# A change to a kernel

A Trainium2 kernel in raw Bass. Each change is traced through the code before it is run; then its result is given, and at the end why.

## The inputs

From the reference program:

~~~python
D_MODEL = 1024
BATCH = 1
SEQ = 512
DEPTH = 2
MEM_LEN = 256
SB_HEADS = 8
SB_HEAD_DIM = 64
SB_WIDTH = SB_HEADS * SB_HEAD_DIM
SB_BLOCK = 128
GDN_HEADS = 4
GDN_HEAD_DIM = 128
GDN_WIDTH = GDN_HEADS * GDN_HEAD_DIM
GDN_CHUNK = 64
CONV_WIDTH = 4
MIX_WIDTH = SB_WIDTH + GDN_WIDTH
OFF_SB = 3 * SB_WIDTH
OFF_GQKV = OFF_SB + 3 * GDN_WIDTH
OFF_GZ = OFF_GQKV + GDN_WIDTH
OFF_GA = OFF_GZ + GDN_HEADS
N_IN = OFF_GA + GDN_HEADS
XATTN_HEADS = 4
XATTN_HEAD_DIM = D_MODEL // XATTN_HEADS
D_FF = 2816
RMS_EPS = 1e-6
L2_EPS = 1e-6
F32 = jnp.float32
HEAD_DIM = 64
D_MIX = D_MODEL
N_HEADS_FOX = D_MIX // (2 * HEAD_DIM)
N_HEADS_DIL = D_MIX // (2 * HEAD_DIM)
D_FOX = N_HEADS_FOX * HEAD_DIM
D_DIL = N_HEADS_DIL * HEAD_DIM
N_IN_2 = 4 * D_FOX + N_HEADS_FOX + 4 * D_DIL
PLE_DIM = 256
ROPE_THETA = 500000.0
ROPE_DIM = HEAD_DIM // 4
DILATED_PATTERNS = ((128, 1), (512, 4), (2048, 16))
BLOCK = 128
EPS = 1e-6
NEG = -1e30
FORGET_BIAS_INIT = 3.0
_drawn_inputs = setup_inputs
def setup_inputs(seed=0):
    out = dict(first_inputs(seed))
    for name, value in second_inputs(seed + 1).items():
        if name != "x":
            out[name + "_2"] = value
    return out
def setup_inputs(seed=0):
    import zlib
    import numpy as np
    out = dict(_drawn_inputs(seed))
    spreads = {}
    factors = {'ffn1_norm': 4.939,
     'sb_out_norm': 4.295,
     'gdn_out_norm': 6.884,
     'xattn_norm': 8.0,
     'mem_norm': 8.0,
     'ffn2_norm': 7.545,
     'final_norm': 3.119,
     'norm_g_2': 3.229,
     'b_f_2': 47.808,
     'qk_norm_g_2': 5.925,
     'ple_norm_g_2': 12.395}
    for name, (base, spread) in spreads.items():
        noise = np.random.default_rng([zlib.crc32(name.encode()), seed]).standard_normal(out[name].shape)
        drawn = base * np.exp(spread * noise) if base else spread * noise
        out[name] = jnp.asarray(drawn.astype(out[name].dtype))
    for name, factor in factors.items():
        out[name] = (out[name] * factor).astype(out[name].dtype)
    return out
~~~

## The kernel

This version passes the check below. Parts that the changes do not touch are left out, as marked.

~~~python
import numpy as np
import concourse.bass as bass
from concourse import mybir
F32 = mybir.dt.float32
F32R = mybir.dt.float32r
I32 = mybir.dt.int32
ALU = mybir.AluOpType
ACT = mybir.ActivationFunctionType
AX = mybir.AxisListType
P = 128
D = 1024
S = 512
M = 256
DEPTH = 2
# ... lines 15 to 40 left out
    at, off = {}, 0
    for name, n in parts:
        at[name] = (off, n)
# ... lines 44 to 57 left out
        at, n = CON[name]
# ... lines 59 to 68 left out
        at = CON["levels"][0] + n * HALF
        c[:, at:at + HALF] = (i // (2 * b) == j // (2 * b)) & (i // b % 2 == 1) & (j // b % 2 == 0)
    at = CON["levels"][0] + (LEVELS - 1) * HALF
# ... lines 72 to 90 left out
        at = CON["dilated"][0] + (TB - 1 - n) * P
# ... lines 92 to 95 left out
class Signal:
    def __init__(self, k, name, count):
        self.sem, self.base = k.semaphore(name), k.claim(name, count)
# ... lines 99 to 121 left out
class Kernel:
    RAWS, HIGHS, BANKS = 3, 2, 4
    PARTS = (4, 2)
    def __init__(self, nc, slabs):
        self.nc, self.slabs = nc, slabs
        self.top = -(-nc.sbuf_base // 64) * 64
        self.counts, self.semaphores = {}, {}
        self.order = []
# ... lines 130 to 133 left out
        raw = self.top
        self.raw = keep("slab_raw", [P, self.RAWS, SLAB])
        self.wl = self.at("slab_lo", [P, self.RAWS, SLAB], raw, F32R)
# ... lines 137 to 154 left out
        self.loaded = [nc.alloc_semaphore(f"slab_loaded_{j}") for j in range(self.RAWS)]
        self.hi_ready = nc.alloc_semaphore("slab_hi_ready")
        self.split_done = nc.alloc_semaphore("slab_split")
# ... lines 158 to 167 left out
        self.act_done = nc.alloc_semaphore("act_applied")
        self.hid_ready = nc.alloc_semaphore("hidden")
        self.hh_ready = nc.alloc_semaphore("hidden_hi")
        self.hl_ready = nc.alloc_semaphore("hidden_lo")
        self.gated = nc.alloc_semaphore("gated")
        self.params_in = nc.alloc_semaphore("params_in")
# ... lines 174 to 179 stand in the diff
        self.first_split = self.gated, self.claim("gated", parts)
    def semaphore(self, name):
        if name not in self.semaphores:
            self.semaphores[name] = self.nc.alloc_semaphore(name)
        return self.semaphores[name]
# ... lines 185 to 187 left out
    def clear(self):
        counting = [*self.loaded, self.hi_ready, self.split_done, self.slab_used, self.half_done,
# ... lines 190 to 196 left out
    def at(self, name, shape, offset, dt=F32):
# ... lines 198 to 204 left out
    def claim(self, what, n=1):
        at = self.counts.get(what, 0)
        self.counts[what] = at + n
        return at
    def c(self, name, lo=0, n=None):
        at, size = CON[name]
        return self.con[:, at + lo:at + lo + (size - lo if n is None else n)]
# ... lines 212 to 215 left out
    def first_load(self, sp, q):
        part, a, b = self.first_parts(0)[q]
        t = slice(a * 2 * P, b * 2 * P)
        sp.dma_start(self.raw[:, 0, t], self.slabs[self.order[0][0]][:, t]).then_inc(self.x_in[a], 16)
    def first_high(self, act, g, q):
# ... lines 221 to 223 left out
        self.nc.scalar.activation(self.wh[:, g, t], self.raw[:, g, t], ACT.Copy) \
            .then_inc(self.hi_ready if part is None else self.first_hi[0], 1)
    def first_low(self, dve, g, q):
        part, a, b = self.first_parts(g)[q]
        t = slice(a * 2 * P, b * 2 * P)
        dve.wait_ge(*((self.hi_ready, g + 1) if part is None else (self.first_hi[0], self.first_hi[1] + part + 1)))
        self.nc.vector.tensor_tensor(self.wl[:, g, t], self.raw[:, g, t], self.wh[:, g, t].bitcast(F32), ALU.subtract) \
            .then_inc(self.split_done if part is None else self.first_split[0], 1)
    def first_ready(self, pe, g, i):
        for part, a, b in self.first_parts(g):
            if i == a:
                pe.wait_ge(*((self.split_done, g + 1) if part is None else (self.first_split[0], self.first_split[1] + part + 1)))
    def load(self, sp, g):
        if g < len(self.order):
            at, w, *half = self.order[g]
            if g >= self.RAWS:
                sp.wait_ge(self.slab_used, g - self.RAWS + 1)
            to, of = self.raw[:, g % self.RAWS, 0:w], self.slabs[at][:, 0:w]
# ... lines 242 to 244 left out
            sp.dma_start(to, of).then_inc(self.loaded[g % self.RAWS], 16)
    def high(self, act, g):
        if g < len(self.order):
            w = self.order[g][1]
            act.wait_ge(self.loaded[g % self.RAWS], 16 * (g // self.RAWS + (g % self.RAWS > 0)))
            if g >= self.HIGHS:
                act.wait_ge(self.slab_used, g - self.HIGHS + 1)
            self.nc.scalar.activation(self.wh[:, g % self.HIGHS, 0:w], self.raw[:, g % self.RAWS, 0:w],
                                      ACT.Copy).then_inc(self.hi_ready, 1)
    def low(self, dve, g):
        if g < len(self.order):
            w = self.order[g][1]
            dve.wait_ge(self.hi_ready, g + 1)
# ... lines 258 to 263 stand in the diff
        dve.wait_ge(self.hi_ready, g + 1)
        ins = self.nc.vector.tensor_tensor(self.wl[:, g % self.RAWS, t], self.raw[:, g % self.RAWS, t],
                                           self.wh[:, g % self.HIGHS, t].bitcast(F32), ALU.subtract)
        if half:
            ins.then_inc(self.split_done, 1)
    def weights(self, g):
        return lambda at, n=P: (self.wh[:, g % self.HIGHS, at:at + n], self.wl[:, g % self.RAWS, at:at + n])
    def wide_weights(self, g, i):
        return tuple(a.rearrange("p (s k c) -> p k s c", s=2, k=KC // 2)[:, i]
                     for a in (self.wh[:, g % self.HIGHS, :], self.wl[:, g % self.RAWS, :]))
    def products(self, out, left, right, start, stop):
        for n, (a, c) in enumerate(((0, 0), (0, 1), (1, 0))):
# ... lines 276 to 310 left out
class NextX:
    ADDS = KC - 1
    def __init__(self, k, x, gain):
        self.k, self.x, self.gain = k, x, gain
        self.x0 = k.claim("x", KC) if x is not None else None
        self.sq0, self.add0 = k.claim("sq", KC), k.claim("adds", self.ADDS)
# ... lines 317 to 319 left out
    def high(self, act, c):
        k = self.k
        k.nc.scalar.activation(self.x[0][:, c, :], k.h[:, c, :], ACT.Copy, scale=self.gain[:, c:c + 1]) \
# ... lines 323 to 329 left out
    def scalar(self, act, c):
        if self.x is not None:
# ... lines 332 to 339 left out
    def add(self, dve, c):
        k, nc = self.k, self.k.nc
        if c >= 1:
# ... lines 343 to 345 left out
            nc.vector.tensor_tensor(k.sumsq[:], k.sumsq[:], k.sq[:, c % 2, :], ALU.add).then_inc(k.sums, 1)
    def vector(self, dve, c):
        if self.x is not None:
            self.low(dve, c)
        self.add(dve, c)
class Norm:
    def __init__(self, k, x, columns=False):
        self.k, self.x, self.columns = k, x, columns
        self.total0 = k.claim("total")
        self.log0 = k.claim("norm_steps", 2 if columns else 1)
        self.ready = k.claim("norms") + 1
# ... lines 357 to 400 left out
class FoldedX(NextX):
# ... lines 402 to 413 left out
    def vector(self, dve, c):
        super().vector(dve, c)
        if c >= 1:
# ... lines 417 to 419 left out
            self.k.nc.vector.tensor_tensor(self.sum2[:], self.sum2[:], self.sq2[:, c % 2, :], ALU.add) \
                .then_inc(self.added.sem, 1)
class FoldedNorm(Side):
    FIRST = 8
    def __init__(self, k, x):
        self.k, self.x = k, x
        self.total0 = k.claim("total")
        self.ready = k.claim("norms") + 1
        self.first, self.logs = k.sq[:, 0, :], k.sq[:, 1, :]
# ... lines 429 to 431 left out
    def norm_tensor(self, pe):
# ... lines 433 to 435 left out
        for n, total in enumerate((k.sumsq, self.x.sum2)):
# ... lines 437 to 441 left out
    def norm_scalar(self, act):
# ... lines 443 to 450 left out
        nc.scalar.activation(self.first, self.logs, ACT.Exp, scale=-0.5).then_inc(self.scaled.sem, 1)
        for n, a in enumerate((k.rstd, k.rcol)):
# ... lines 453 to 457 left out
    def norm_vector(self, dve):
# ... lines 459 to 462 left out
        for n, (a, logs) in enumerate(((k.rstd, self.logs), (k.rcol, self.col_logs[:]))):
            dve.wait_ge(*self.scaled.at(n + 6))
            nc.vector.tensor_tensor(a[:], a[:], logs, ALU.add).then_inc(self.made.sem, 1)
        dve.wait_ge(k.rstd_ready, self.ready)
    def vector(self, dve, s):
# ... lines 468 to 470 left out
        if 0 <= c < KC:
            k.nc.vector.scalar_tensor_tensor(out=k.h[:, c, :], in0=k.h[:, c, :], scalar=k.fin[:, c:c + 1],
                                             in1=self.first, op0=ALU.mult, op1=ALU.mult)
class Run:
    def __init__(self, slabs, at, width, moving, evac, kind="pair", extra=None, before=None):
        self.slabs, self.at, self.width, self.moving, self.evac = slabs, at, width, moving, evac
        self.kind, self.extra, self.before = kind, extra, before
# ... lines 478 to 480 left out
class Project(Stage):
    def __init__(self, k, runs, x=None, norm=None, sides=(), first=False):
        self.k, self.x, self.norm, self.sides, self.first = k, x, norm, list(sides), first
# ... lines 484 to 486 left out
        self.slabs = [(r, i) for r in runs for i in range(r.slabs)]
        self.g0 = k.claim("slab", len(self.slabs))
        self.jobs = []
        for s, (r, i) in enumerate(self.slabs):
            k.order.append((r.at + i - i % 2, r.width, i % 2) if r.kind == "wide" else (r.at + i, r.width))
# ... lines 492 to 494 left out
            elif r.kind == "wide":
                made = [*((k.half_done, k.claim("half") + 1) for n in range(r.moving[2] // P - 1)), ends] if i % 2 else []
            elif r.kind == "tokens" and r.moving[2] == M:
                made = [ends]
            else:
                made = [(k.half_done, k.claim("half") + 1), ends]
            self.jobs.append([Job(k.claim("job"), *m) for m in made])
        for r in runs:
            r.evac.claim(k)
# ... lines 504 to 516 left out
    def scalar(self, act):
        for s, (r, i) in enumerate(self.slabs):
            for side in self.sides:
                side.scalar(act, s)
            if s == 0 and self.norm is not None:
# ... lines 522 to 524 left out
            if (s or not self.first) and not (self.split_later and s == len(self.slabs) - 1):
# ... lines 526 to 528 left out
    def vector(self, dve):
        k = self.k
        for s, (r, i) in enumerate(self.slabs):
            for side in self.sides:
                side.vector(dve, s)
            for n, job in enumerate(self.jobs[s]):
                if s == 0 and n == 0 and self.norm is not None:
# ... lines 536 to 540 left out
            if (s or not self.first) and not (self.split_later and s == len(self.slabs) - 1):
# ... lines 542 to 544 left out
    def tensor(self, pe):
        k = self.k
        for s, (r, i) in enumerate(self.slabs):
            for side in self.sides:
                side.tensor(pe, s)
            early = self.first and s < len(k.PARTS)
            if not early:
                pe.wait_ge(k.split_done, self.g0 + s + 1)
            if r.before is not None:
# ... lines 554 to 557 left out
            fresh = self.x is not None and s == 0
# ... lines 559 to 568 left out
            if s == 0 and self.norm is not None and not self.first:
                self.norm.norm_tensor(pe)
    def pair(self, pe, r, s, fresh, early):
# ... lines 572 to 576 left out
        if fresh:
            for i in range(KC):
# ... lines 579 to 581 left out
                first, last = product(0, i), product(1, i)
        else:
            for i in range(KC):
                if early:
                    k.first_ready(pe, s, i)
                first = product(0, i)
# ... lines 588 to 591 left out
        first.then_inc(k.half_done, 1)
# ... lines 593 to 606 left out
    def wide(self, pe, r, s, i):
# ... lines 608 to 610 left out
        for tb, job in enumerate(jobs):
# ... lines 612 to 634 left out
    def gate(self, pe, r, s, fresh, i):
# ... lines 636 to 639 left out
        def plain(out, t):
# ... lines 641 to 649 left out
        if r.evac.last(i):
            gate(k.ps[:, jobs[0].bank, :]).then_inc(jobs[0].sem, 1)
            for half, (out, t) in enumerate(r.evac.halves(k, jobs)):
                mm = plain(out, t)
# ... lines 654 to 656 left out
        else:
            plain(k.ps[:, jobs[0].bank, :], slice(0, S)).then_inc(jobs[0].sem, 1)
            gate(k.ps[:, jobs[1].bank, :]).then_inc(jobs[1].sem, 1)
class Evacuation:
    def claim(self, k):
        pass
# ... lines 663 to 666 left out
class CopyOut(Evacuation):
    def __init__(self, dest, rows, cols=S, scale=None, then=None):
        self.dest, self.rows, self.cols, self.scale, self.then = dest, rows, cols, scale, then
    def scalar(self, k, act, jobs, n, i):
        if self.then is not None:
# ... lines 672 to 674 left out
    def vector(self, k, dve, jobs, n, i):
        to, of = self.dest[:, 2 * i + n, 0:self.cols], k.ps[:, jobs[n].bank, 0:self.cols]
        if self.scale is None:
# ... lines 678 to 687 left out
        to = self.dest[:, 2 * n:2 * n + 2, i * 2 * P:(i + 1) * 2 * P]
# ... lines 689 to 695 left out
        to = self.dest[:, n, i // 2 * S:(i // 2 + 1) * S]
        k.nc.vector.tensor_scalar(to, k.ps[:, jobs[n].bank, :], self.columns[:, n:n + 1], None, ALU.mult) \
            .then_inc(k.bank_free, 1)
class AddOut(Evacuation):
    def __init__(self, scale, next_x):
        self.scale, self.next_x = scale, next_x
    def chunk(self, jobs, n, i):
        return 2 * i + n if len(jobs) == 2 else i // 2
    def vector(self, k, dve, jobs, n, i):
        h = k.h[:, self.chunk(jobs, n, i), :]
        k.nc.vector.scalar_tensor_tensor(out=h, in0=k.ps[:, jobs[n].bank, :], scalar=self.scale, in1=h,
                                         op0=ALU.mult, op1=ALU.add).then_inc(k.bank_free, 1)
# ... lines 708 to 712 left out
class SwigluOut(Evacuation):
    def __init__(self, hh, hl, silu, hid):
        self.hh, self.hl, self.silu, self.hid = hh, hl, silu, hid
    def claim(self, k):
        self.n0 = k.claim("hidden", FC)
        self.a0 = k.claim("act", FC)
    def vector(self, k, dve, jobs, n, i):
        to = (self.silu, self.hid)[n][:, i % 2, :]
        k.nc.vector.tensor_tensor(to, k.ps[:, jobs[n].bank, :], k.rstd[:], ALU.mult).then_inc(k.bank_free, 1)
    def scalar(self, k, act, jobs, n, i):
# ... lines 723 to 726 left out
        else:
            act.wait_ge(k.hid_ready, self.n0 + i + 1)
            k.nc.scalar.activation(self.hh[:, i, :], self.hid[:, i % 2, :], ACT.Copy).then_inc(k.hh_ready, 1)
# ... lines 730 to 739 left out
class GateOut(Evacuation):
# ... lines 741 to 743 left out
    def claim(self, k):
        self.a0, self.g0 = k.claim("act", KC), k.claim("gated", KC)
        if self.next_x is None:
            self.half_ready = k.claim("half") + 1
            self.mixed0 = k.claim("gated", 2)
    def last(self, i):
        return self.next_x is None and i == KC - 1
# ... lines 751 to 761 left out
    def mix_half(self, k, dve, jobs, i, half):
# ... lines 763 to 766 left out
        k.nc.vector.tensor_tensor(h, h, a, ALU.add).then_inc(k.bank_free, 1)
    def scalar(self, k, act, jobs, n, i):
# ... lines 769 to 773 left out
        if self.next_x is not None:
            act.wait_ge(k.bank_free, jobs[1].n + 1)
            self.next_x.scalar(act, i)
    def finish(self, k, dve, jobs, n, i):
# ... lines 778 to 787 left out
        k.nc.vector.tensor_tensor(h, h, a, ALU.add).then_inc(k.bank_free, 1)
        if self.next_x is not None:
# ... lines 790 to 873 left out
    at, n = PAR1[name]
    return k.par1[:, l, at:at + n]
def par2(k, l, name):
    at, n = PAR2[name]
    return k.par2[:, l, at:at + n]
class HeadNorm(Side):
# ... lines 880 to 912 left out
    def scalar(self, act, s):
        nc, ps = self.k.nc, self.k.ps
        for p, t, a, job in self.turned(s, 3):
# ... lines 916 to 918 left out
            nc.scalar.activation(self.turn_hi[:], a, ACT.Copy).then_inc(self.turn_hi_ready.sem, 1)
        for p, a, job, is_q in self.due(s, 1):
# ... lines 921 to 927 left out
            nc.scalar.activation(self.sq_hi[:], self.buf(p), ACT.Copy).then_inc(self.hi_ready.sem, 1)
# ... lines 929 to 962 left out
    def by_cosine(self, dve, s):
        nc = self.k.nc
        for p, t, a, job in self.turned(s, 4):
# ... lines 966 to 968 left out
            nc.vector.tensor_tensor(a, a, self.sine(p, t), ALU.add).then_inc(self.done.sem, 1)
    def vector(self, dve, s):
# ... lines 971 to 981 left out
        for p, a, job, is_q in self.due(s, 2):
# ... lines 983 to 986 left out
            if job[3] is None:
                dve.wait_ge(*self.normed.at(p + 1))
                dve.sem_inc(self.done.sem, 1)
# ... lines 990 to 1088 left out
class SplitInput(Side):
    def __init__(self, k, src, hi, lo, buf, after):
        self.k, self.src, self.hi, self.lo, self.buf, self.after = k, src, hi, lo, buf, after
# ... lines 1092 to 1096 left out
    def scalar(self, act, s):
        if s == 1:
            act.wait_ge(*self.landed.at(16))
            self.k.nc.scalar.activation(self.hi[:], self.buf[:], ACT.Copy).then_inc(self.hi_ready.sem, 1)
# ... lines 1101 to 1108 left out
UNITS = TB * GD_HEADS
# ... lines 1110 to 1133 left out
class Mixer(Stage):
# ... lines 1135 to 1137 left out
        self.k, self.l, self.x, self.qk, self.v, self.raw, self.z, self.tokens = k, l, x, qk, v, raw, z, tokens
        self.memT, self.mem_gain = memT, gain
        at = hbm(STREAM1, l * SLABS1, "gdn")
# ... lines 1141 to 1155 left out
        self.ident, self.after = (k.at(f"sb_{n}", [P, P], k.sumsq_at + at, F32R) for n, at in (("identity", 0), ("after", 512)))
# ... lines 1157 to 1223 left out
        at = KEY_AT[c][TB - 1 - tb]
# ... lines 1225 to 1290 left out
    def tensor(self, pe):
# ... lines 1292 to 1295 left out
        def scores(p):
            order = ((0, 2), (1, 0), (0, 0), (1, 1), (0, 1), (1, 3), (0, 3), (1, 2))
# ... lines 1298 to 1345 left out
        def slab_ready(s):
            if s >= 1:
                pe.wait_ge(*self.banks_free.at(s))
            pe.wait_ge(k.split_done, self.g0 + s + 1)
# ... lines 1350 to 1364 left out
        pe.wait_ge(k.split_done, self.g0)
# ... lines 1366 to 1534 left out
    def tensor_scan(self, pe):
# ... lines 1536 to 1546 left out
        for c in range(TB):
            if c >= 1:
# ... lines 1549 to 1555 left out
                if c == 1:
                    pe.wait_ge(*self.mem_split.at(1))
                    pe.wait_ge(k.split_done, self.g0 + SB_HEADS + 1)
# ... lines 1559 to 1578 left out
    def scalar(self, act):
        k, nc, g = self.k, self.k.nc, self.gates
        raw, sc = self.raw, self.scores()
# ... lines 1582 to 1612 left out
        nc.scalar.activation(self.ident[:], k.c("ident"), ACT.Copy).then_inc(self.signs.sem, 1)
        nc.scalar.activation(self.after[:], k.c("cumul", 0, P), ACT.Copy, scale=-1e30).then_inc(self.signs.sem, 1)
# ... lines 1615 to 1619 left out
        for p in range(self.PAIRS):
# ... lines 1621 to 1630 left out
            nc.scalar.activation(self.prob[:, 0:3 * S], sc[:, 0:3 * S], ACT.Copy).then_inc(self.turned_copied.sem, 1)
# ... lines 1632 to 1641 left out
            if p >= 1:
                for c in range(4 * p - 4, 4 * p):
                    act.wait_ge(*self.conv_ready.at(c + 1))
                    nc.scalar.activation(raw[:, c, :], self.acc[c % 4], ACT.Silu).then_inc(self.conv_silu.sem, 1)
# ... lines 1646 to 1681 left out
        for c in range(TB):
            act.wait_ge(*self.w_ready.at(c + 1))
            nc.scalar.activation(self.of(self.kbg, c), self.bank(c), ACT.Copy).then_inc(self.w_copied.sem, 1)
# ... lines 1685 to 1703 left out
        to, col = (self.kend, g.kend) if part else (self.kbg, g.bg)
# ... lines 1705 to 1717 left out
    def vector(self, dve):
        k, nc, g = self.k, self.k.nc, self.gates
        raw, ps, sc = self.raw, self.k.ps, self.scores()
# ... lines 1721 to 1945 left out
    def vector_scan(self, dve):
# ... lines 1947 to 1951 left out
        for c in range(TB):
# ... lines 1953 to 1967 left out
            else:
# ... lines 1969 to 1974 left out
                nc.vector.tensor_tensor(then, then, self.bank(2 + c % 2), ALU.add).then_inc(self.state_ready.sem, 1)
# ... lines 1976 to 1981 left out
class GdnNorm(Side):
# ... lines 1983 to 1992 left out
    def scalar(self, act, s):
# ... lines 1994 to 2016 left out
        elif s == 5:
            for c in range(4):
                act.wait_ge(*self.gated.at(c + 1))
                nc.scalar.activation(self.x[0][:, 4 + c, :], self.y[:, c, :], ACT.Copy).then_inc(self.hi_ready.sem, 1)
        elif s == 4:
            act.wait_ge(*self.mixer.normed.at(12))
            for c in range(4):
                nc.scalar.activation(self.x[0][:, c, :], self.mixer.o[:, c, :], ACT.Copy).then_inc(self.mixer.hi_ready.sem, 1)
# ... lines 2025 to 2107 left out
class CrossAttend(Stage):
    TURNED = 6
    def __init__(self, k, slabs, x, queries, to, at, q, kt, v):
        self.k, self.x, self.queries, self.to, self.q, self.kt, self.v = k, x, queries, to, q, kt, v
# ... lines 2112 to 2114 left out
        self.jobs = [[Job(k.claim("job"), k.half_done, k.claim("half") + 1),
                      Job(k.claim("job"), k.slab_used, self.g0 + s + 1)] for s in range(2)]
# ... lines 2117 to 2122 left out
        self.mx, self.nm, self.sm, self.ri = (
            k.scratch(n, [P, B], at + 12288 + 32 * i)
            for i, n in enumerate(("row_max", "minus_row_max", "row_sum", "row_scale")))
# ... lines 2126 to 2144 left out
    def tensor(self, pe):
# ... lines 2146 to 2159 left out
        def slab(s):
            pe.wait_ge(k.split_done, self.g0 + s + 1)
            w = k.weights(self.g0 + s)
            for c, job in enumerate(self.jobs[s]):
# ... lines 2164 to 2213 left out
    def scalar(self, act):
# ... lines 2215 to 2221 left out
        def scale(u):
            act.wait_ge(*self.inv_ready.at(u + 1))
            nc.scalar.activation(self.weights(u), self.weights(u), ACT.Copy, scale=self.col(self.ri, u)) \
# ... lines 2225 to 2231 left out
        def copy_first(h):
# ... lines 2233 to 2235 left out
            nc.scalar.activation(self.pt[:, h % 2, 0, :], ps[:, self.TURNED, :], ACT.Copy) \
              .then_inc(self.pt_first.sem, 1)
        def high(h):
            for c in (2 * h, 2 * h + 1):
                act.wait_ge(*self.y_ready.at(c + 1))
                nc.scalar.activation(self.to[0][:, c, :], k.sq[:, c % 2, :], ACT.Copy).then_inc(self.hi_ready.sem, 1)
# ... lines 2242 to 2255 left out
    def vector(self, dve):
# ... lines 2257 to 2277 left out
        def queries(s):
            for n, job in enumerate(self.jobs[s]):
# ... lines 2280 to 2318 left out
class AttendPairs(Stage):
    TURNED = 4
    OUT = 6
    UNITS = 3
    BLOCKS = ((0, 1), (2,), (3,))
    WIDTH = (384, 384, 512)
    def __init__(self, k, before, heads, slab, gates, to, at, scores, bias, value, table, gate):
        self.k, self.to, self.scores, self.bias, self.value, self.table, self.gate = k, to, scores, bias, value, table, gate
        self.before, self.heads, self.gates, self.n, self.x = before, heads, gates, len(before.slabs), to
        before.split_later = True
# ... lines 2329 to 2331 left out
        k.order.append((slab, SLAB))
        self.g0 = k.claim("slab")
        self.jobs = [Job(k.claim("job"), k.half_done, k.claim("half") + 1),
                     Job(k.claim("job"), k.slab_used, self.g0 + 1)]
        for c, job in enumerate(self.jobs):
# ... lines 2337 to 2339 left out
        self.nm, self.sm, self.ri = (
            k.scratch(n, [P, 8], at + 24576 + 32 * i) for i, n in enumerate(("minus_row_max", "row_sum", "row_scale")))
# ... lines 2342 to 2371 left out
        at = 2 * sum(self.WIDTH[:n]) + c * self.WIDTH[n]
        return self.prob[:, at:at + self.WIDTH[n]]
    def blocks(self, u):
        at = 0
# ... lines 2376 to 2383 left out
    def tensor(self, pe):
        k, nc = self.k, self.k.nc
        units, pairs = HEADS2 * self.UNITS, HEADS2
        def score(u):
# ... lines 2388 to 2390 left out
            for i, (tb, at) in enumerate(self.blocks(u)):
# ... lines 2392 to 2437 left out
        pe.wait_ge(k.split_done, self.g0 + 1)
# ... lines 2439 to 2470 left out
    def scalar(self, act):
# ... lines 2472 to 2482 left out
        def keep(u):
# ... lines 2484 to 2486 left out
            if self.by_scalar(u):
                nc.scalar.activation(self.kept(u, 0), self.half(u, 0), ACT.Copy).then_inc(self.pt_a.sem, 1)
            nc.scalar.activation(self.kept(u, 1), self.half(u, 1), ACT.Copy).then_inc(self.pt_b.sem, 1)
        def high(p):
            act.wait_ge(*self.y_ready.at(p + 1))
            nc.scalar.activation(xh[:, p, :], y[:, p % 2, :], ACT.Copy).then_inc(self.hi_ready.sem, 1)
# ... lines 2493 to 2511 left out
    def vector(self, dve):
# ... lines 2513 to 2515 left out
        def top(u):
# ... lines 2517 to 2520 left out
            for c in range(2):
                for tb, at in self.blocks(u):
                    ins = nc.vector.tensor_tensor_reduce(self.weights(u, c)[:, at], self.bank(u, c)[:, at],
                                                         self.table(u // self.UNITS)[:, S - (tb + 1) * P:S],
                                                         -1.0, 3e38, ALU.add, ALU.min,
# ... lines 2526 to 2555 left out
        for side in self.before.sides:
            if side is not self.heads:
# ... lines 2558 to 2579 left out
class RopeTables(Side):
# ... lines 2581 to 2595 left out
    def vector(self, dve, s):
# ... lines 2597 to 2601 left out
        elif s == 1:
# ... lines 2603 to 2607 left out
            chain(nc.vector.tensor_scalar(turns[:], turns[:], self.MAGIC, None, ALU.add))
            chain(nc.vector.tensor_scalar(turns[:], turns[:], -self.MAGIC, None, ALU.add))
            for c in self.STEPS:
                chain(nc.vector.scalar_tensor_tensor(out=ang[:], in0=turns[:], scalar=-c, in1=ang[:],
                                                     op0=ALU.mult, op1=ALU.add))
# ... lines 2613 to 2616 left out
        elif s == 3:
# ... lines 2618 to 2620 left out
            nc.vector.tensor_scalar(cos, cos, -2.0, 1.0, ALU.mult, ALU.add).then_inc(self.done.sem, 1)
# ... lines 2622 to 2626 left out
class BiasTables:
# ... lines 2628 to 2633 left out
    def make(self, k, dve, chain):
# ... lines 2635 to 2637 left out
        for at in (0, 64):
            half = slice(at, at + 64)
            chain(nc.vector.tensor_tensor(self.pick[half], k.c("ident", at, HEADS2)[half],
                                          k.c("ident", at + 32, HEADS2)[half], ALU.add))
# ... lines 2642 to 2644 left out
class Ffn(Stage):
    HALF, BLOCK, COLS = FC // 2, KC // 2, S // 2
    NORM_AT = 5
    UNITS, LAST = 7, FC + KC
    A11, S1, S2, A12, S3, S4, A22 = range(UNITS)
    def __init__(self, k, name_at, x, gain, next_x, sides=(), first=False):
        self.k, self.x, self.gain, self.next_x, self.first = k, x, gain, next_x, first
# ... lines 2652 to 2659 stand in the diff
            for j in range(half * self.HALF, (half + 1) * self.HALF):
                self.add("plain" if j < self.plain else "seven", j, at_in + j, SLAB)
            for c in range(KC):
                self.add("deep", (c, half), at_out + 2 * c + half, FSLAB)
        self.sevens = [s for s, a in enumerate(self.slabs) if a.kind == "seven"]
        n = len(self.sevens)
        self.n0, self.a0, self.p0 = k.claim("hidden", FC), k.claim("act", FC), k.claim("plain_hidden", self.plain)
# ... lines 2667 to 2678 left out
        self.free = {dt: a[:, self.plain:].rearrange("p j n s -> p (j n) s") for dt, a in self.hid.items()}
# ... lines 2680 to 2682 left out
        self.fifths = k.at("fifth_product", [P, 2, self.COLS], k.xa_at + 6 * 2048)
    def add(self, kind, j, at, width):
        k, g = self.k, self.g0 + len(self.slabs)
        k.order.append((at, width))
        if kind == "plain":
            made = [(k.half_done, k.claim("half") + 1), (k.slab_used, g + 1)]
# ... lines 2689 to 2694 stand in the diff
        return self.sevens.index(s)
    def hidden(self, j, dt=F32R):
        n = j % self.HALF
        return tuple(self.spare[dt][:, 7 + 8 * i, :] if n == self.HALF - 1 else self.hid[dt][:, n, i, :] for i in range(2))
    def group(self, s):
        j = self.slabs[s].j
        return 2 if j == self.plain else (j // self.HALF + j + 1) % 2
    def raw_half(self, a, s, half):
        return a[:, self.slabs[s].g % self.k.RAWS, half * 2 * S:(half + 1) * 2 * S]
# ... lines 2704 to 2719 left out
    def parts(self, s, u, n):
        if u in (self.S2, self.S3, self.S4):
            i = (self.S2, self.S3, self.S4).index(u)
            t = slice(n * P, (n + 1) * P)
            return self.highs(s, 4 + i, 1)[:, t], self.sums(s, F32R)[:, i, t]
        c, half = {self.A11: (0, 0), self.S1: (1, 0), self.A12: (0, 1), self.A22: (1, 1)}[u]
        t = slice((2 * n + c) * P, (2 * n + c + 1) * P)
        return self.highs(s, 2 * half, 2)[:, t], self.raw_half(self.k.wl, s, half)[:, t]
# ... lines 2728 to 2734 left out
    def more(self, s):
        return s or not self.first
    def sync(self, sp):
        for s in range(len(self.slabs)):
            if s == self.LAST + 1:
                for side in self.sides:
# ... lines 2741 to 2746 stand in the diff
        k = self.k
        for s, slab in enumerate(self.slabs):
            for side in self.sides:
                side.tensor(pe, s)
            for job in slab.jobs:
                if job.n >= k.BANKS:
                    pe.wait_ge(k.bank_free, job.n - k.BANKS + 1)
            if slab.kind == "plain":
# ... lines 2755 to 2757 left out
            else:
                self.tensor_deep(pe, s)
    def tensor_plain(self, pe, s):
        k, slab = self.k, self.slabs[s]
        w, (xh, xl) = k.weights(slab.g), k.xa
# ... lines 2763 to 2768 stand in the diff
            for i in range(KC):
                if early:
                    k.first_ready(pe, s, i)
                elif i == self.NORM_AT:
                    self.norm.norm_tensor(pe)
                self.x.input_ready(pe, i)
                first, last = product(0, i), product(1, i)
        else:
            for i in range(KC):
                if early:
                    k.first_ready(pe, s, i)
                first = product(0, i)
# ... lines 2781 to 2784 left out
        first.then_inc(k.half_done, 1)
# ... lines 2786 to 2793 left out
    def tensor_seven(self, pe, s):
        k, n = self.k, self.nth(s)
        gate, up, third = self.banks(s)
        for u, out in enumerate((gate, third, up, gate, up, third, up)):
            if n == 0 and u == self.A11:
                pe.wait_ge(*self.x_lo.at(self.UNITS))
            if u == self.A11:
                pe.wait_ge(*self.unit_lo.at(2 * n + 1))
            elif u == self.S2:
                pe.wait_ge(*self.unit_lo.at(2 * n + 2))
            elif u == self.A12:
                pe.wait_ge(k.split_done, self.slabs[s].g + 1)
            if u == self.S2:
                pe.wait_ge(*self.seeded.at(n + 1))
            elif u == self.S3:
                pe.wait_ge(*self.joined.at(2 * n + 1))
            elif u == self.A22:
                pe.wait_ge(*self.joined.at(2 * n + 2))
            mm = self.tensor_unit(s, u, out, u < self.S2)
            mm.then_inc(self.part.sem if u < self.A22 else k.slab_used, 1)
    def tensor_deep(self, pe, s):
        k, slab = self.k, self.slabs[s]
        c, half = slab.j
        w = k.weights(slab.g)
        pe.wait_ge(k.split_done, slab.g + 1)
# ... lines 2819 to 2824 left out
    def scalar(self, act):
        k = self.k
        for s, slab in enumerate(self.slabs):
# ... lines 2828 to 2832 left out
            if now is not None and slab.kind == "plain":
                self.scalar_enter(act, s)
                continue
            if slab.kind == "plain":
                act.wait_ge(k.bank_free, slab.jobs[0].n + 1)
                a = self.hidden(slab.j, F32)[0]
                k.nc.scalar.activation(a, a, ACT.Silu).then_inc(k.act_done, 1)
# ... lines 2840 to 2845 stand in the diff
            self.scalar_x(act, s, 0)
            if slab.kind != "deep":
                if slab.kind == "plain":
                    act.wait_ge(k.hid_ready, self.p0 + slab.j + 1)
                else:
                    act.wait_ge(k.bank_free, slab.jobs[1].n + 1)
                k.nc.scalar.activation(self.hidden(slab.j)[0], self.hidden(slab.j, F32)[1], ACT.Copy).then_inc(k.hh_ready, 1)
# ... lines 2853 to 2856 left out
            if now is not None:
                self.scalar_seed(act, now)
            if ahead is not None:
                self.scalar_first(act, ahead)
            if now is not None:
                self.scalar_keep(act, now)
            if ahead is not None:
                self.scalar_sums(act, ahead)
            if now is not None:
                self.scalar_silu(act, now, 0)
                self.scalar_silu(act, now, 1)
    def scalar_enter(self, act, s):
        k, slab, now, ahead = self.k, self.slabs[s], s + 1, s + 2
# ... lines 2870 to 2879 left out
        k.nc.scalar.activation(self.hidden(slab.j)[0], product, ACT.Copy).then_inc(k.hh_ready, 1)
        self.scalar_silu(act, now, 0)
        self.scalar_silu(act, now, 1)
    def scalar_ready(self, act, s):
        k, g = self.k, self.slabs[s].g
        act.wait_ge(k.loaded[g % k.RAWS], 16 * (g // k.RAWS + (g % k.RAWS > 0)))
        act.wait_ge(k.slab_used, g - 1)
    def scalar_second(self, act, s):
        k = self.k
        k.nc.scalar.activation(self.highs(s, 2, 2), self.raw_half(k.raw, s, 1), ACT.Copy).then_inc(k.hi_ready, 1)
    def scalar_first(self, act, s):
        k = self.k
        act.wait_ge(*self.summed.at(4 * self.nth(s) + 2))
        k.nc.scalar.activation(self.highs(s, 0, 2), self.raw_half(k.raw, s, 0), ACT.Copy).then_inc(self.unit_hi.sem, 1)
    def scalar_sums(self, act, s):
        act.wait_ge(*self.summed.at(4 * self.nth(s) + 4))
        self.k.nc.scalar.activation(self.highs(s, 4, 3), self.sums(s, F32).rearrange("p n c -> p (n c)"), ACT.Copy) \
            .then_inc(self.unit_hi.sem, 1)
    def scalar_seed(self, act, s):
# ... lines 2899 to 2901 left out
        self.k.nc.scalar.activation(up, gate, ACT.Copy).then_inc(self.seeded.sem, 1)
    def scalar_keep(self, act, s):
        n = self.nth(s)
        act.wait_ge(*self.part.at(6 * n + 2))
        self.k.nc.scalar.activation(self.fifth(s), self.banks(s)[2], ACT.Copy).then_inc(self.kept.sem, 1)
# ... lines 2907 to 2910 left out
        to = self.hidden(self.slabs[s].j, F32)[0][:, half * self.COLS:(half + 1) * self.COLS]
        k.nc.scalar.activation(to, third if half else gate, ACT.Silu).then_inc(k.act_done if half else k.bank_free, 1)
    def scalar_x(self, act, s, part):
        made = {(0, 0): ((self.A11, 1),), (0, 1): ((self.A12, 2), (self.S4, 2)),
                (1, 0): ((self.S3, 3), (self.S1, 4)), (1, 1): ((self.S2, 5), (self.A22, 6))}
        for u, n in made.get((s - self.x_from, part), ()):
            act.wait_ge(*self.x_made.at(n))
            self.k.nc.scalar.activation(self.bh[:, u], self.bx[:, u], ACT.Copy).then_inc(self.x_hi.sem, 1)
    def vector(self, dve):
        k, nc = self.k, self.k.nc
        for s, slab in enumerate(self.slabs):
            now, ahead = self.seven(s + 1), self.seven(s + 2)
            for side in self.sides:
                side.vector(dve, s)
            if s == 0:
                self.norm.norm_vector(dve)
# ... lines 2927 to 2932 stand in the diff
                    nc.vector.tensor_tensor(to, k.ps[:, job.bank, :], k.rstd[:], ALU.mult).then_inc(k.bank_free, 1)
            elif slab.kind == "seven":
# ... lines 2935 to 2943 stand in the diff
                (hh, hl), (silu, product) = self.hidden(slab.j), self.hidden(slab.j, F32)
                if slab.kind == "plain":
                    dve.wait_ge(k.act_done, self.a0 + slab.j + 1)
                    dve.wait_ge(k.bank_free, slab.jobs[1].n + 1)
                    nc.vector.tensor_tensor(product, silu, product, ALU.mult).then_inc(k.hid_ready, 1)
                self.vector_x(dve, s, 1)
# ... lines 2950 to 2953 left out
            if now is not None:
                self.vector_join(dve, now, 0)
            if ahead is not None:
                self.vector_first(dve, ahead)
                self.vector_rests(dve, ahead)
            if now is not None:
                self.vector_join(dve, now, 1)
            if ahead is not None:
                self.vector_second(dve, ahead)
    def vector_enter(self, dve, s):
        k, slab, now, ahead = self.k, self.slabs[s], s + 1, s + 2
        (hh, hl), (silu, product) = self.hidden(slab.j), self.hidden(slab.j, F32)
        for job, to in zip(slab.jobs, (silu, product)):
# ... lines 2967 to 2979 left out
    def vector_add(self, dve, s):
        k, slab = self.k, self.slabs[s]
        h, job = k.h[:, slab.j[0], :], slab.jobs[0]
        dve.wait_ge(job.sem, job.value)
        k.nc.vector.scalar_tensor_tensor(out=h, in0=k.ps[:, job.bank, :], scalar=0.5, in1=h, op0=ALU.mult, op1=ALU.add) \
            .then_inc(k.bank_free, 1)
    def vector_hidden(self, dve, s):
        k, slab = self.k, self.slabs[s]
# ... lines 2988 to 2992 left out
    def vector_sums(self, dve, s):
        k, n, g = self.k, self.nth(s), self.slabs[s].g
        a11, a21 = self.raw_block(k.raw, s, 0, 0), self.raw_block(k.raw, s, 1, 0)
        a12, a22 = self.raw_block(k.raw, s, 0, 1), self.raw_block(k.raw, s, 1, 1)
        s2, s3, s4 = (self.sums(s, F32)[:, i, :].rearrange("p (k n) -> p k n", n=P) for i in range(3))
        dve.wait_ge(k.loaded[g % k.RAWS], 16 * (g // k.RAWS + (g % k.RAWS > 0)))
        dve.wait_ge(k.slab_used, g - 1)
        k.nc.vector.tensor_tensor(s3, a11, a21, ALU.subtract).then_inc(self.summed.sem, 1)
        k.nc.vector.tensor_tensor(a21, a21, a22, ALU.add).then_inc(self.summed.sem, 1)
# ... lines 3002 to 3005 left out
    def vector_first(self, dve, s):
        k = self.k
        dve.wait_ge(*self.unit_hi.at(2 * self.nth(s) + 1))
        k.nc.vector.tensor_tensor(self.raw_half(k.wl, s, 0), self.raw_half(k.raw, s, 0), self.highs(s, 0, 2).bitcast(F32),
# ... lines 3010 to 3014 left out
    def vector_second(self, dve, s):
        k = self.k
        dve.wait_ge(k.hi_ready, self.slabs[s].g + 1)
        k.nc.vector.tensor_tensor(self.raw_half(k.wl, s, 1), self.raw_half(k.raw, s, 1), self.highs(s, 2, 2).bitcast(F32),
                                  ALU.subtract).then_inc(k.split_done, 1)
    def vector_join(self, dve, s, second):
# ... lines 3021 to 3024 left out
        k.nc.vector.tensor_tensor(self.last_quarter(s) if second else third, up, self.fifth(s), ALU.add) \
            .then_inc(self.joined.sem, 1)
    def vector_x(self, dve, s, part):
        k, nc = self.k, self.k.nc
        b11, t1, t2, b21, t3, b22, t4 = (self.bx[:, u] for u in range(self.UNITS))
        at = s - self.x_from, part
        if at[0] == 0:
            self.vector_row(part)
        elif at == (1, 0):
            dve.wait_ge(*self.x_made.at(2))
            nc.vector.tensor_tensor(t3, b22, t1, ALU.subtract).then_inc(self.x_made.sem, 1)
            nc.vector.tensor_tensor(t1, t1, b11, ALU.subtract).then_inc(self.x_made.sem, 1)
        elif at == (1, 1):
            dve.wait_ge(*self.x_made.at(4))
# ... lines 3039 to 3046 stand in the diff
            nc.vector.tensor_tensor(self.bl[:, u], self.bx[:, u], self.bh[:, u].bitcast(F32), ALU.subtract) \
                .then_inc(self.x_lo.sem, 1)
    def vector_row(self, half):
        k = self.k
        first, step = ((self.A11, 1), (self.A12, 2))[half]
        for n in range(self.BLOCK):
            c = half * self.BLOCK + n
            ins = k.nc.vector.scalar_tensor_tensor(
                out=self.bx[:, first:first + step + 1:step, n, :], in0=k.h[:, c, :].rearrange("p (t s) -> p t s", t=2),
                scalar=self.gain[:, c:c + 1], in1=k.rstd[:].rearrange("p (t s) -> p t s", t=2), op0=ALU.mult, op1=ALU.mult)
        ins.then_inc(self.x_made.sem, 1)
class FirstLayer:
    def __init__(self, k, l, memT):
# ... lines 3060 to 3062 left out
        self.raw = k.scratch("gdn_qkv", [P, 12, S], 0)
# ... lines 3064 to 3077 left out
    def ffn(self, name, x, next_x, sides=(), first=False):
        return Ffn(self.k, (self.at(f"{name}_in"), self.at(f"{name}_out")), x, self.gain(f"{name}_norm"), next_x, sides, first)
# ... lines 3080 to 3084 left out
        at = self.at("sb_qk")
# ... lines 3086 to 3089 left out
    def mix(self):
        self.mixer = Mixer(self.k, self.l, self.a, self.qk, self.v, self.raw, self.z[:], self.ab, self.tokens,
# ... lines 3092 to 3113 left out
class SecondLayer:
# ... lines 3115 to 3149 left out
    def mix(self):
# ... lines 3151 to 3153 left out
        def scores(out, p, tb, c, first):
            qk, i = of(p, self.fox_qk, self.dil_qk)
            half = slice(64 * c, 64 * c + 64)
            return k.nc.tensor.matmul(out, qk[half, i, tb * P:(tb + 1) * P], qk[half, 4 + i, 0:(tb + 1) * P],
                                      start=first, stop=False, skip_group_check=True)
# ... lines 3159 to 3161 left out
        def add(out, left, right):
            return k.nc.tensor.matmul(out, left, right, start=False, stop=True, skip_group_check=True)
        def bias(out, p, n, c):
            if p < H // 2:
# ... lines 3166 to 3168 left out
                return add(out, pick.broadcast_to([64, P]), self.key_sum[half, at:at + wide])
# ... lines 3170 to 3185 left out
def build(nc, xT, memT, slabs, par1_in, par2_in, fin, con, pT, pos, out):
# ... lines 3187 to 3191 left out
    first = [FirstLayer(k, l, memT) for l in range(DEPTH)]
# ... lines 3193 to 3195 left out
    for l, layer in enumerate(first):
# ... lines 3197 to 3202 left out
        x = NextX(k, k.xa, first[l + 1].gain("ffn1_norm")) if l + 1 < DEPTH else FoldedX(k, k.xa, 49152)
# ... lines 3204 to 3206 left out
    for l, layer in enumerate(second):
# ... lines 3208 to 3233 left out
        at, n = table[name]
# ... lines 3235 to 3266 left out
    slabs = np.zeros((SLABS + 4, P, SLAB), np.float32)
    at = 0
# ... lines 3269 to 3287 left out
~~~

## The check

Each version is built for the chip and then run in the instruction-level simulator with its race detector on. The run must end, and the outputs must be finite and agree with the reference within bounds. A version can fail by a data race, a semaphore race, a deadlock, NaN or inf, wrong values, a read of memory that it has not written, or a refusal by the build. The simulator fills memory that was never written with NaN and refuses most reads of bytes that still belong to an earlier tile.

## Change 1, to the kernel above

~~~diff
--- before.py
+++ after.py
@@ -174,6 +174,8 @@
         self.const_in = nc.alloc_semaphore("constants_in")
         self.ones_set = nc.alloc_semaphore("ones_set")
         self.stored = nc.alloc_semaphore("stored")
+        self.negated = self.semaphore("slab_negated")
+        self.rest_landed = self.semaphore("slab_rest_landed")
         self.x_in = [nc.alloc_semaphore(f"x_in_{c}") for c in range(KC)]
         parts = sum(self.PARTS) - len(self.PARTS)
         self.first_hi = self.act_done, self.claim("act", parts)
@@ -258,6 +260,17 @@
             self.nc.vector.tensor_tensor(self.wl[:, g % self.RAWS, 0:w], self.raw[:, g % self.RAWS, 0:w],
                                          self.wh[:, g % self.HIGHS, 0:w].bitcast(F32), ALU.subtract) \
                 .then_inc(self.split_done, 1)
+    def negate(self, act, g):
+        w = self.order[g][1]
+        self.nc.scalar.activation(self.wl[:, g % self.RAWS, 0:w], self.raw[:, g % self.RAWS, 0:w], ACT.Copy, scale=-1.0) \
+            .then_inc(self.negated, 1)
+    def rest(self, pool, g, n):
+        at, w = self.order[g]
+        pool.wait_ge(self.negated, n + 1)
+        self.nc.gpsimd.dma_start(self.wl[:, g % self.RAWS, 0:w], self.slabs[at][:, 0:w], accum_op=ALU.add) \
+            .then_inc(self.rest_landed, 16)
+    def rest_ready(self, pe, n):
+        pe.wait_ge(self.rest_landed, 16 * (n + 1))
     def low_half(self, dve, g, half):
         w = self.order[g][1] // 2
         t = slice(half * w, (half + 1) * w)
@@ -2652,8 +2665,10 @@
         self.norm, self.sides = Norm(k, x), list(sides)
         for side in self.sides:
             side.of = self
+        self.plain, self.x_from = (5, 1) if first else (4, 0)
+        self.more_from = int(first)
+        self.rest0 = k.claim("rest", self.plain - 2 - self.more_from)
         at_in, at_out = name_at
-        self.plain, self.x_from = (6, 1) if first else (5, 0)
         self.slabs = []
         self.g0 = k.claim("slab", 2 * (self.HALF + KC))
         for half in range(2):
@@ -2689,6 +2704,9 @@
         else:
             made = [(k.slab_used, g + 1)] * (2 if kind == "seven" else 1)
         self.slabs.append(Slab(kind, j, g, [Job(k.claim("job"), *m) for m in made]))
+    def rest_of(self, s):
+        n = s - 2 - self.more_from
+        return self.rest0 + n if 0 <= n and s < self.plain else None
     def seven(self, s):
         return s if s < len(self.slabs) and self.slabs[s].kind == "seven" else None
     def nth(self, s):
@@ -2741,6 +2759,9 @@
                     side.sync(sp)
             self.k.load(sp, self.g0 + s + 3)
     def gpsimd(self, pool):
+        for s, slab in enumerate(self.slabs):
+            if self.rest_of(s) is not None:
+                self.k.rest(pool, slab.g, self.rest_of(s))
         for side in self.sides:
             side.gpsimd(pool)
     def tensor(self, pe):
@@ -2763,6 +2784,8 @@
         early = self.first and s < len(k.PARTS)
         if not early:
             pe.wait_ge(k.split_done, slab.g + 1)
+        if self.rest_of(s) is not None:
+            k.rest_ready(pe, self.rest_of(s))
         def product(c, i):
             return k.products(k.ps[:, slab.jobs[c].bank, :], w((i * 2 + c) * P), (xh[:, i, :], xl[:, i, :]), i == 0, i == KC - 1)
         if s == 0:
@@ -2840,6 +2863,8 @@
             if ahead is None:
                 if self.more(s):
                     k.high(act, slab.g + 2)
+                if self.rest_of(s + 2) is not None:
+                    k.negate(act, slab.g + 2)
             else:
                 self.scalar_ready(act, ahead)
                 self.scalar_second(act, ahead)
@@ -2927,6 +2952,8 @@
             if now is not None and slab.kind == "plain":
                 self.vector_enter(dve, s)
                 continue
+            if s > self.x_from:
+                self.vector_x(dve, s, 0)
             if slab.kind == "plain":
                 for job, to in zip(slab.jobs, self.hidden(slab.j, F32)):
                     dve.wait_ge(job.sem, job.value)
@@ -2935,9 +2962,12 @@
                 self.vector_hidden(dve, s)
             else:
                 self.vector_add(dve, s)
-            self.vector_x(dve, s, 0)
+            if s <= self.x_from:
+                self.vector_x(dve, s, 0)
             if ahead is not None:
                 self.vector_sums(dve, ahead)
+            elif self.rest_of(s + 2) is not None:
+                dve.sem_inc(k.split_done, 1)
             elif self.more(s):
                 k.low(dve, slab.g + 2)
             if slab.kind != "deep":
@@ -3039,8 +3069,8 @@
             nc.vector.tensor_tensor(t2, b22, t1, ALU.subtract).then_inc(self.x_made.sem, 1)
             dve.wait_ge(*self.x_made.at(5))
             nc.vector.tensor_tensor(t4, b21, t2, ALU.subtract).then_inc(self.x_made.sem, 1)
-        rest = {(2, 0): ((self.A11, 1), (self.S3, 4)), (2, 1): ((self.S1, 5), (self.S2, 6), (self.A12, 2)),
-                (3, 0): ((self.S4, 3), (self.A22, 7))}
+        rest = {(2, 0): ((self.A11, 1), (self.A12, 2), (self.S4, 3), (self.S3, 4)),
+                (2, 1): ((self.S1, 5), (self.S2, 6), (self.A22, 7))}
         for u, n in rest.get(at, ()):
             dve.wait_ge(*self.x_hi.at(n))
             dve.wait_ge(*self.x_made.at(6))
~~~

### Trace

1. The diff, in order.
- Kernel init: two new semaphores, `slab_negated` and `slab_rest_landed`, one of each for the whole kernel.
- `negate`, `rest`, `rest_ready`: ScalarE writes `wl[g % 3]` from `raw[g % 3]`; a GpSimd accumulating DMA adds the DRAM slab into the same `wl` slot; TensorE waits `16 * (n + 1)`.
- `Ffn.__init__`: `plain` goes from 6/5 to 5/4; `more_from` and a claim of `rest` counts are added.
- `rest_of`: maps a slab index to a count.
- `gpsimd`: rests are issued before the sides' GpSimd work.
- `tensor_plain`: one extra wait.
- `scalar`: `negate` after `high`.
- `vector`: part 0 of `vector_x` moves ahead of the evacuation for `s > x_from`; `sem_inc(k.split_done, 1)` replaces `low` on rest slabs.
- `vector_x`: the seven low parts now finish at (2, 1) rather than (3, 0).

2. Counts of `rest_of`. With `first` false, `plain` = 4 and `more_from` = 0, so `n = s - 2` gives s = 2, 3 and the claim is 4 - 2 - 0 = 2. With `first` true, `plain` = 5 and `more_from` = 1, so s = 3, 4 and the claim is 5 - 2 - 1 = 2. A count of 0 is safe because every test is `is not None`. ACT calls `negate` at s = 0, 1 (or 1, 2), where `ahead` = `seven(s + 2)` is None. The next trip has `ahead` = `seven(plain)` and goes to `scalar_ready`. Negates, rests and PE waits agree in number and order.

3. Does the arithmetic give the low part? `negate` writes -raw into an F32R view, which is minus the same rounding that `high` makes. The DMA then adds raw: raw - hi. The Trainium skill's DMA page ties both accumulation and casting, a float32r destination included, to the GpSimd path, and `rest` uses `nc.gpsimd`. It does not say whether the two combine in one DMA, so this is a small open risk. The destination names each element once.

4. Buffer reuse. Does `negate(g)` overwrite `wl` while PE still reads slab g - 3? `high(g)` comes just before on ACT and waits `slab_used >= g - 1`, so slabs through g - 2 are done. Does the load of g + 3 overwrite `raw` under `negate`? That load waits `slab_used >= g + 1`; PE finishes slab g only after `rest_landed`, which follows `negated`. Both close.

5. Who orders `wh` now that the DVE no longer waits `hi_ready` for a rest slab? PE waits `rest_landed`, the DMA waits `negated`, and `negate` follows `high` on ScalarE, whose queue is strict FIFO by the skill's PSUM page. `hi_ready` itself still rises by one per slab, so `vector_second`'s `hi_ready, g + 1` holds. The access is ordered.

6. `rest_landed`. For `first` false and the first such stage, with r = `rest0`, the queue on Pool is: wait `negated >= r + 1`; DMA A into slab 2's `wl`, +16; wait `negated >= r + 2`; DMA B into slab 3's `wl`, +16. There is no wait on A between them. PE at slab 2 executes `pe.wait_ge(self.rest_landed, 16 * (r + 1))`.
Can B be in flight while A is? B needs `negate` of slab 3, which ACT runs at s = 1 after `high(g0 + 3)`: `loaded` plus `slab_used >= g0 + 2`, meaning slabs 0 and 1 are used. Both precede PE's slab 2 wait, so nothing in that chain depends on A landing. B is therefore free to be issued while A is outstanding.

7. Does queue order save it? Both DMAs go through GpSimd. The skill's DMA page says each of 16 engines posts its own +1, nothing orders DMAs across those engines, and two DMAs in flight on one semaphore let a wait for the first be filled by early completions of the second. Example: with r = 0, A has 15 increments and B has 1, so the value is 16. PE passes the wait for A while one engine's share of A is missing. The plain loader avoids exactly this with `self.loaded[g % self.RAWS]`, one semaphore per slot, where a slot's next load waits for `slab_used`. Here one semaphore serves two overlapping transfers. Different increments can meet the wait.

8. Same test for `first` true: `high(g0 + 4)` waits `slab_used >= g0 + 3`, which is slab 2, while A feeds slab 3. PE's wait at slab 3 again stands after B's enabling event. The fault recurs in each Ffn. Between stages, the next stage's rests come after PE used both rest slabs of the earlier stage, so only the pair inside one stage overlaps. The second wait, `16 * (r + 2)`, needs both transfers and is sound.

9. `split_done`. `sem_inc` waits for nothing, whereas `low` incremented on completion. Can it overtake the low of the slab before? For `first` false, DVE at s = 0 first goes through `norm_vector` and waits on slab 0's jobs; at s = 1 the preceding increment is itself a `sem_inc`. For `first` true, the low of slab 2 should lie in omitted lines, followed by slab 1's evacuation waits and row operations. The skill says a sequencer instruction waits for dispatch, not for completion, so this is a secondary doubt. It points to the same class and is not proven by printed lines.

10. The x schedule. ACT issues A11 = 1, A12 = 2, S4 = 3, S3 = 4, S1 = 5, S2 = 6, A22 = 7; the new `rest` table uses those same numbers. DVE at (2, 0) needs `x_hi` 4, made by ACT in the previous trip from `x_made` 3, which DVE made in that trip. At (2, 1) it needs 7, made at (1, 1). No cycle arises. The seven `x_lo` increments finish at s = `plain` - 2 in both cases, before the first seven's `x_lo.at(7)`.

11. Moving to fewer plain slabs. Job claims per Ffn stay 44 + 16 = 60 whichever kind is used. `group` keys on j, so its parity still follows j. The placement of `bx`, `sums` and `highs(s, 4, 3)` is left out, so aliasing cannot be settled. `free` grows by one hidden slot.

12. Pool order. Rests now stand before `side.gpsimd(pool)`. Would a side's DMA be needed before the second negate? The bodies of those methods and the list of sides are left out; a deadlock there cannot be shown.

13. Weighing. Buffer ordering, arithmetic and x counts hold. The printed lines do establish two unordered GpSimd DMAs counting on one semaphore, with PE waiting for the intermediate multiple of 16. That ambiguity does not depend on which transfer actually lands first, though timing may usually favour A and so hide stale data. The forecast is a semaphore race at the first `rest_ready` wait of an Ffn. The remaining chance lies in the checker accepting same-queue DMA increments as ordered.

Verdict before the run: it fails with a semaphore race (chance of passing: 30 in 100).

### Result

The version failed with a semaphore race.

~~~text
SemaphoreRace: Pool (I-906) increments semaphore 125:slab_rest_landed from 16 to 32 and is not ordered after PE (I-10971)'s wait for it >= 16, which can be met by Pool (I-904) (incremented it to 16) and also by this update: on hardware the wait may pass after either.
~~~

## Trying a fix

Steps 6 and 7 found this: Pool's I-904 and I-906 are the first two rests, taking slab_rest_landed to 16 and 32, while PE's I-10971 waits for 16. Making Pool wait for A's full count before B orders the increments without another semaphore.

~~~diff
--- before.py
+++ after.py
@@ -268,4 +268,6 @@
         at, w = self.order[g]
         pool.wait_ge(self.negated, n + 1)
+        if n:
+            pool.wait_ge(self.rest_landed, 16 * n)
         self.nc.gpsimd.dma_start(self.wl[:, g % self.RAWS, 0:w], self.slabs[at][:, 0:w], accum_op=ALU.add) \
             .then_inc(self.rest_landed, 16)
~~~

Each rest after the first is issued once 16 * n has arrived, so its 16 increments follow every increment that PE's earlier wait counts. Those earlier transfers depend on nothing later in the Pool stream, so no cycle arises. Counts and space stay the same. What remains is a fault hidden behind this one, most likely at the sem_inc on split_done or in left-out aliases of the x buffers. Chance of passing: 77 in 100.

The patched version passed the check.

The run confirms that waiting for 16 * n before DMA n clears the message; the patched version was not run on a chip. The patch cures the fault: the next increments start only after all those that PE's wait counts. It gives up the overlap of the two rests inside a stage. A semaphore per in-flight transfer would keep that overlap. Across stages the added wait repeats an order that already held.

## Why change 1 failed

For a wait for at least a count, an uncounted increment is safe when it is ordered after the wait or after the increments that the wait counted; the second rest was ordered after neither. The rule for DMAs comes from the Trainium skill's DMA page: a GpSimd DMA's 16 engines each post their own +1, and two DMAs in flight on one semaphore can let a wait pass before the first has landed. Before the change `low` made these parts on the DVE and counted them on `split_done`, with no DMA involved.

On a chip PE could then multiply by a partly summed `wl`; not run.

The trace in hindsight. Steps 6 and 7 decided it, and the example in step 7, 15 increments of A and 1 of B, recounts to 16.

Step 9's second doubt, that a `sem_inc` could overtake the low of an earlier slab, is neither confirmed nor refuted by the first message. The patched version keeps `dve.sem_inc(k.split_done, 1)` unchanged and passed, which settles it for the checker only.

The patched version also settles the float32r accumulation doubt of step 3 for the build and simulator. Steps 11 and 12 rested on left-out lines; the patched version passed with the schedule and the place of the rests before `side.gpsimd(pool)` unchanged. Step 11's "`group` keys on j" is incomplete: `group` also returns 2 where `j == self.plain`, so that case moves from j = 6 or 5 to j = 5 or 4.

To carry over. When a change makes several DMAs count on one semaphore and a consumer waits for an intermediate multiple of 16, check that each DMA which the wait does not count is issued after that wait or after the full count of the DMAs that it counts has arrived, or that each in-flight transfer has its own semaphore.
